# A change to a kernel

A Trainium2 kernel in Tile for eight cores. Each change is traced through the code before it is run; then its result is given, and at the end why.

## The inputs

From the reference program:

~~~python
D_MODEL = 1024
BATCH = 1
SEQ = 512
DEPTH = 1
CHUNK = 64
EPS = 1e-6
D_MIX = D_MODEL
ATT_HEADS = 8
ATT_KV_HEADS = 2
ATT_HEAD_DIM = 64
ATT_REP = ATT_HEADS // ATT_KV_HEADS
WINDOW = 128
WIN_CHUNKS = WINDOW // CHUNK
ATT_WIDTH = ATT_HEADS * ATT_HEAD_DIM
KV_WIDTH = ATT_KV_HEADS * ATT_HEAD_DIM
SGU_WIDTH = D_MIX - ATT_WIDTH
SGU_GROUPS = 4
SGU_GROUP_DIM = SGU_WIDTH // SGU_GROUPS
SGU_LEN = 128
IN_WIDTH = ATT_WIDTH + 2 * KV_WIDTH + 2 * SGU_WIDTH
PEER_HEADS = 8
N_KEYS = 128
N_EXPERTS = N_KEYS * N_KEYS
PEER_TOPK = 16
D_KEY = 256
D_HALF = D_KEY // 2
PEER_TOKEN_BLOCK = 128
kernel_name = "hybrid_swa_sink_gmlp_peer_block"
_drawn_inputs = setup_float32
def setup_float32(seed: int = 0) -> dict:
    key = jax.random.key(0)
    ks = jax.random.split(key, 20)
    D = D_MODEL
    nrm = lambda k, shape, s: jax.random.normal(k, shape, jnp.float32) * s
    gain = lambda k: 1.0 + nrm(k, (DEPTH, D), 0.05)
    return {
        "x": nrm(ks[0], (BATCH, SEQ, D), 1.0),
        "c": nrm(ks[1], (BATCH, D), 1.0),
        "w_ada": nrm(ks[2], (DEPTH, D, 6 * D), 0.5 * D ** -0.5),
        "b_ada": nrm(ks[3], (DEPTH, 6 * D), 0.01),
        "g_pre_mix": gain(ks[4]),
        "g_post_mix": gain(ks[5]),
        "g_pre_ffn": gain(ks[6]),
        "g_post_ffn": gain(ks[7]),
        "w_in": nrm(ks[8], (DEPTH, D, IN_WIDTH), D ** -0.5),
        "attn_sinks": nrm(ks[9], (DEPTH, ATT_HEADS), 1.0),
        "sgu_norm": 1.0 + nrm(ks[10], (DEPTH, SGU_WIDTH), 0.05),
        "sgu_w": nrm(ks[11], (DEPTH, SGU_GROUPS, SGU_LEN, SGU_LEN), SGU_LEN ** -0.5),
        "sgu_b": 1.0 + nrm(ks[12], (DEPTH, SGU_GROUPS, SGU_LEN), 0.1),
        "w_out": nrm(ks[13], (DEPTH, D_MIX, D), D_MIX ** -0.5),
        "peer_query": nrm(ks[14], (DEPTH, D, PEER_HEADS * D_KEY), D ** -0.5),
        "peer_keys": nrm(ks[15], (DEPTH, PEER_HEADS, 2, N_KEYS, D_HALF), D_HALF ** -0.5),
        "peer_down": nrm(ks[16], (DEPTH, N_EXPERTS, D), D ** -0.5),
        "peer_up": nrm(ks[17], (DEPTH, N_EXPERTS, D), D ** -0.5),
    }
def setup_float32(seed=0):
    import zlib
    import numpy as np
    out = dict(_drawn_inputs(seed))
    spreads = {}
    factors = {'g_post_ffn': 4.136, 'attn_sinks': 4.288}
    for name, (base, spread) in spreads.items():
        noise = np.random.default_rng([zlib.crc32(name.encode()), seed]).standard_normal(out[name].shape)
        drawn = base * np.exp(spread * noise) if base else spread * noise
        out[name] = __import__('jax').numpy.asarray(drawn.astype(out[name].dtype))
    for name, factor in factors.items():
        out[name] = (out[name] * factor).astype(out[name].dtype)
    return out
def setup_inputs():
    return {k: jnp.asarray(v).astype(jnp.bfloat16) for k, v in setup_float32(0).items()}
~~~

## The kernel

This version passes the check below. Parts that the changes do not touch are left out, as marked.

~~~python
import numpy as np
import ml_dtypes
from contextlib import ExitStack
import concourse.bass as bass
import concourse.tile as tile
from concourse import mybir
F32 = mybir.dt.float32
BF = mybir.dt.bfloat16
F16 = mybir.dt.float16
I32 = mybir.dt.int32
ACT = mybir.ActivationFunctionType
ALU = mybir.AluOpType
AX = mybir.AxisListType
ET = mybir.EngineType
CORES = ("core_a", "core_b", "hbm")
GROUPS = [list(range(8))]
EPS = 1e-6
MAGIC = 8388608.0
NLE = "natural_log_exp_and_others"
def input_shard_spec():
    return {
        "sgu_w": (None, None, "hbm", None),
        "sgu_b": (None, None, "hbm"),
        "peer_query": (None, None, CORES),
        "peer_keys": (None, CORES, None, None, None),
        "peer_down": (None, CORES, None),
        "peer_up": (None, CORES, None),
    }
def kernel(tc, ins, outs):
# ... lines 30 to 42 left out
    blk_d = nc.inline_tensor(blk_np, name="blk_c")
    sy, sc, gp, ve, te = nc.sync, nc.scalar, nc.gpsimd, nc.vector, nc.tensor
    pid = gp.partition_id()
    spid = sy.partition_id()
    with ExitStack() as stack:
        cst = stack.enter_context(tc.tile_pool(name="cst", bufs=1))
        psum = stack.enter_context(tc.tile_pool(name="psum", bufs=8, space=bass.MemoryType.PSUM))
        stack.enter_context(tc.manual_schedule(engines={ET.PE, ET.DVE, ET.Activation, ET.Pool, ET.SP}))
        def ps(name, dt=F32):
            return psum.tile([128, 512 if dt == F32 else 1024], dt, tag="ps", name=name)
        def T(pool, name, shape, dt, **kw):
            return pool.tile(shape, dt, name=name, **kw)
        downT = T(cst, "downT", [128, 8, 2048], BF)
        wq = T(cst, "wq", [128, 8, 256], BF)
        keysT = T(cst, "keysT", [128, 2, 128], BF)
        HK = (3, 5)
        hall = [T(cst, f"hall{hf}", [128, 8, HK[hf], 64], BF) for hf in range(2)]
        lall = T(cst, "lall", [128, 8, 8, 64], BF)
        ident = T(cst, "ident", [128, 128], F32)
        identb = T(cst, "identb", [128, 128], BF)
        ident16 = T(cst, "ident16", [128, 128], F16)
        iotab = T(cst, "iotab", [128, 128], BF)
        iotai = T(cst, "iotai", [128, 128], I32)
        selb = T(cst, "selb", [128, 4, 64], BF)
# ... lines 67 to 71 left out
        modall = T(cst, "modall", [128, 48], F32)
        modc = T(cst, "modc", [128, 48], F32)
        pc = T(cst, "pc", [128, 84], F32)
        scr = T(cst, "scr", [1, 8], F32)
        scrb = T(cst, "scrb", [1, 8], BF)
        gg2 = T(cst, "gg2", [128, 8], F32)
        x1T = T(cst, "x1T", [128, 8, 64], F32)
        h2h = [T(cst, f"h2h{hf}", [128, HK[hf], 64], BF) for hf in range(2)]
        h2l = T(cst, "h2l", [128, 8, 64], BF)
        x1f = T(cst, "x1f", [128, 3, 128], F32)
        ggf = T(cst, "ggf", [128, 128], F32)
        ggl = T(cst, "ggl", [64, 256], F32)
        fs = ExitStack()
        fr = fs.enter_context(tc.tile_pool(name="front", bufs=1))
# ... lines 86 to 88 left out
        ADA = ((0, 3), (24, 2), (40, 1))
        w_ada = [T(cst if e == 2 else fr, f"w_ada{e}", [128, 8, n * 128], BF) for e, (_, n) in enumerate(ADA)]
        wi_sv = T(fr, "wi_sv", [128, 8, 512], BF)
        wi_su = T(fr, "wi_su", [128, 8, 512], BF)
# ... lines 93 to 99 left out
        wo = ins["w_out"][0]
        def load_ada(e):
            c0, n = ADA[e]
            for k0 in (0, 4):
                sy.dma_start(out=w_ada[e][:, k0:k0 + 4, :],
                             in_=wa[:, k0:k0 + 4, bass.ds(spid * (n * 128) + c0 * 128, n * 128)])
        def load_wi(w, k0, k1, c0, c1):
            sy.dma_start(out=w[:, k0:k1, :], in_=wi[:, k0:k1, c0:c1])
        load_wi(wi_sv, 0, 4, 1280, 1792)
        wsn = T(fr, "wsn", [64, 4, 128], BF)
        wsr = T(fr, "wsr", [64, 4, 128], BF)
        sgw = ins["sgu_w"][0].rearrange("g i j -> i g j")
        sy.dma_start(out=wsr[:], in_=sgw)
        load_ada(0)
        load_wi(wi_sv, 4, 8, 1280, 1792)
        sy.dma_start(out=flags[:], in_=flags_d[bass.ds(spid, 1), :, :].rearrange("o p f -> (o p) f"))
        gains = ("g_pre_mix", "g_post_mix", "g_pre_ffn", "g_post_ffn")
        for i in (0, 1):
            sy.dma_start(out=prow[i * 8:i * 8 + 8, :], in_=col(ins[gains[i]][0]))
        load_wi(wi_qkv, 0, 3, 0, 768)
        dns = []
        def load_down(*parts):
            for i in parts:
                if i % 2 == 0:
                    dns.append(T(cst, f"dn{i // 2}", [128, 2, 1024], BF, tag="dn", bufs=5))
                sy.dma_start(out=dns[i // 2][:, i % 2, :], in_=ins["peer_down"][0, i * 128:i * 128 + 128, :])
        sc.dma_start(out=crow[:], in_=col(ins["c"][0]))
        sc.dma_start(out=prow[36:84, :], in_=col(ins["b_ada"][0]))
        sc.dma_start(out=prow[32:36, :], in_=col(ins["sgu_norm"][0]))
        for i in (2, 3):
            sc.dma_start(out=prow[i * 8:i * 8 + 8, :], in_=col(ins[gains[i]][0]))
        gp.dma_start(out=xt[64:128, :], in_=ins["x"][0, bass.ds(pid * 64, 64), :])
        gp.dma_start(out=xt[0:64, :], in_=ins["x"][0, bass.ds(((pid + 7) % 8) * 64, 64), :])
        gp.iota(iotai[:], [[1, 128]], base=0, channel_multiplier=0)
        iotap = T(fr, "iotap", [128, 1], I32)
        gp.iota(iotap[:], [[1, 1]], base=0, channel_multiplier=1)
        bB = T(fr, "bB", [128, 4, 64], F32)
        brow = T(fr, "brow", [1, 4, 64], BF)
        gp.dma_start(out=brow[:], in_=ins["sgu_b"][0:1])
# ... lines 139 to 151 left out
        sc.preload_act_table_set(NLE)
        def warm(n):
            pj = ps("pj")
            for _ in range(n):
                te.matmul(pj[:], onesb[:], junk[:], start=True, stop=True)
# ... lines 157 to 176 left out
        ve.tensor_copy(iotab[:], iotai[:])
        def mod_local(e):
            n = ADA[e][1]
            pm = ps("pm")
            pm3 = pm[:, 0:2 * n].rearrange("p (j e) -> p j e", e=2)
            for j in range(n):
                for k in range(8):
                    te.matmul(pm3[:, j, :], w_ada[e][:, k, j * 128:j * 128 + 128], cb[:, k, :],
                              start=(k == 0), stop=(k == 7))
            return pm3
        def mod_send(e, pm3):
            c0, n = ADA[e]
            ve.tensor_reduce(modl[e][:], pm3[:], AX.X, ALU.add)
            if e < 2:
                sy.dma_start(out=scr[:, e:e + 1], in_=modl[e][0:1, 0:1])
            dst = modall[:, c0:c0 + 8 * n].rearrange("p (r j) -> p r j", r=8)
            with tc.collective(replica_groups=GROUPS, shared_outs=[dst], sems=1, stream=f"mod{e}") as cc:
                inc = cc.remote_dma_broadcast_einops(dst, modl[e][:], remote_sem=cc.sems[0],
                                                     repeat="R p f -> S p R f")
                cc.wait_inc(cc.sems[0], inc, acquire=[dst])
        def mod_add(e):
            c0, n = ADA[e]
            s = slice(c0, c0 + 8 * n)
            ve.tensor_tensor(modc[:, s], modall[:, s], pc[:, 36 + c0:36 + c0 + 8 * n], ALU.add)
        ssx = T(fr, "ssx", [128, 4], F32)
        sqj = T(fr, "sqj", [128, 1024], BF)
        sc.activation(sqj[:], xt[:], ACT.Square, accum_out=ssx[:, 0:1])
        sc.activation(ssx[:, 1:2], ssx[:, 0:1], ACT.Ln, scale=1.0 / 1024, bias=epsT[:])
        sc.activation(ssx[:, 2:3], ssx[:, 1:2], ACT.Exp, scale=-0.5)
        pxT = ps("pxT", BF)
        pxT3 = pxT[:].rearrange("p (k t) -> p k t", k=8)
        for k in range(8):
            te.transpose(pxT3[:, k, :], xt[:, k * 128:k * 128 + 128], identb[:])
        pm0 = mod_local(0)
        dg = T(fr, "dg", [128, 128], F32)
        ve.tensor_scalar(dg[:], ident[:], ssx[:, 2:3], None, ALU.mult)
        mod_send(0, pm0)
        load_wi(wi_qkv, 3, 6, 0, 768)
        load_wi(wi_qkv, 6, 8, 0, 768)
        sy.dma_start(out=wi_su[:], in_=wi[:, :, 768:1280])
        load_ada(1)
        for n0, n1 in ((0, 512), (512, 768), (768, 1024)):
            sy.dma_start(out=w_out[:, 4:8, n0:n1], in_=wo[512:1024, n0:n1].rearrange("(g p) n -> p g n", p=128))
            for b in range(2):
                sy.dma_start(out=w_out[64 * b:64 * b + 64, 0:4, n0:n1],
                             in_=wo[256 * b:256 * b + 256, n0:n1].rearrange("(i c) n -> c i n", c=64))
        prs = ps("prs")
        te.matmul(prs[:, 0:128], onesf[:], dg[:], start=True, stop=True)
        pp2 = ps("pp2", BF)
        te.transpose(pp2[:, 0:84], prow[:], identb[0:84, 0:84])
        sc.copy(pc[:], pp2[:, 0:84])
        rsB = T(fr, "rsB", [128, 128], F32)
        ve.tensor_copy(rsB[:], prs[:, 0:128])
        xnT = T(fr, "xnT", [128, 8, 128], F32)
        ve.tensor_tensor(xnT[:], pxT3[:], rsB[:].unsqueeze(1).broadcast_to([128, 8, 128]), ALU.mult)
        sc.preload_act_table(ACT.Gelu)
        warm(6)
        mod_add(0)
        gs1 = T(fr, "gs1", [128, 8], F32)
        ve.scalar_tensor_tensor(gs1[:], modc[:, 8:16], 1.0, pc[:, 0:8], ALU.add, ALU.mult)
# ... lines 237 to 240 left out
        for k in range(8):
            if k in (2, 5, 7):
                sc.activation(h1[:, k, :], xnT[:, k, :], ACT.Identity, bias=modc[:, k:k + 1], scale=gs1[:, k:k + 1])
            else:
                ve.tensor_scalar(h1[:, k, :], xnT[:, k, :], gs1[:, k:k + 1], modc[:, k:k + 1], ALU.mult, ALU.add)
        xT = T(fr, "xT", [128, 8, 64], F32)
        sc.copy(xT[:], pxT3[:, :, 64:128])
# ... lines 248 to 251 left out
        ve.scalar_tensor_tensor(wsn[:, :, 64:128], wsr[:, :, 0:64], flags[0:64, 2:3], wsn[:, :, 64:128],
                                ALU.mult, ALU.add)
        ve.tensor_scalar(mrow[:, :, 0:64], mrow[:, :, 64:128], flags[0:1, 1:2], None, ALU.add)
        sink = T(fr, "sink", [128, 4], F32)
        ve.tensor_copy(sink[:], sinkb[:])
        nsink = T(fr, "nsink", [128, 4], F32)
        ve.tensor_scalar(nsink[:], sinkb[:], -1.0, None, ALU.mult)
        def proj_tok(dst, w):
            for k in range(8):
                te.matmul(dst, h1[:, k, :], w(k), start=(k == 0), stop=(k == 7))
        def proj_col(dst, w, t0):
            for k in range(8):
                te.matmul(dst, w(k), h1[:, k, t0:128], start=(k == 0), stop=(k == 7))
        state = {"i": 0}
        pds = {}
        def dtrans(n):
            for _ in range(n):
                i1 = state["i"]
                if i1 >= 16:
                    return
                state["i"] += 1
                pd = pds[i1] = ps("pd", BF)
                for k in range(8):
                    te.transpose(pd[:, k * 128:k * 128 + 128], dns[i1 // 2][:, i1 % 2, k * 128:k * 128 + 128],
                                 identb[:])
        def dcopy(i1, eng):
            dst = downT[:, :, i1 * 128:i1 * 128 + 128]
            src = pds.pop(i1)[:].rearrange("p (k e) -> p k e", k=8)
            if eng is sc:
                sc.copy(dst, src)
            else:
                ve.tensor_copy(dst, src)
        psv = ps("psv")
        proj_tok(psv[:], lambda k: wi_sv[:, k, :])
# ... lines 286 to 296 left out
        KS = ((0, 6), (6, 8))
# ... lines 298 to 354 left out
        mixed = T(fr, "mixed", [128, 4, 64], F32)
        for g in range(4):
            ve.scalar_tensor_tensor(mixed[:, g, :], pmx[:, g * 64:g * 64 + 64], pc[:, 32 + g:33 + g],
                                    bB[:, g, :], ALU.mult, ALU.add)
        mod_send(1, pm1)
        ch = ExitStack()
        cch = ch.enter_context(tc.collective(replica_groups=GROUPS, sems=3, stream="h2",
                                             shared_outs=[hall[0][:], hall[1][:], lall[:]]))
        load_down(*range(9))
        s3 = T(fr, "s3", [128, 64], F32)
        ve.tensor_copy(s3[:], px3[:, 0:64])
        ve.tensor_tensor(am[:, 6, :], am[:, 3, :], am[:, 5, :], ALU.add)
        ve.reciprocal(am[:, 7, :], am[:, 6, :])
        pn = T(fr, "pn", [128, 4, 128], F16)
        for i in range(4):
            ve.tensor_scalar(pn[:, i, :], pe[:, i, :], am[:, 7, i:i + 1], None, ALU.mult)
        uT = T(fr, "uT", [128, 4, 64], F32)
        sc.activation(uT[:], psu3[:], ACT.Gelu)
# ... lines 373 to 378 left out
        PT = T(fr, "PT", [128, 2, 4, 64], F16)
# ... lines 380 to 386 left out
        warm(1)
        ve.tensor_copy(cat[:, 0:4, :], pO[:, 0:256].rearrange("p (i q) -> p i q", i=4))
        bc8 = lambda ap: ap.unsqueeze(2).broadcast_to([128, ap.shape[1], 64])
        bct = lambda ap, n: ap.unsqueeze(1).broadcast_to([128, n, 64])
        H = (slice(0, HK[0]), slice(HK[0], 8))
        rst = T(fr, "rst", [128, 6, 64], F32)
        comb = T(fr, "comb", [128, 8, 3, 64], BF)
        mixg = T(fr, "mixg", [128, 8, 64], F32)
        mg2 = T(fr, "mg2", [128, 8, 64], F32)
        xg2 = T(fr, "xg2", [128, 8, 64], F32)
        tmp = T(fr, "tmp", [128, 8, 64], F32)
        tmp2 = T(fr, "tmp2", [128, 8, 64], F32)
        h2 = T(fr, "h2", [128, 8, 64], F32)
        gxT = T(fr, "gxT", [128, 8, 64], F32)
        gp.tensor_tensor(gxT[:], xT[:], bc8(gg1[:]), ALU.mult)
        pss1 = ps("pss1")
        for n0, n1 in ((0, 4), (4, 6), (6, 8)):
            pmix = ps("pmix")
            for n in range(n0, n1):
# ... lines 406 to 410 left out
            ve.tensor_tensor(mixg[:, h], pmix3[:], bc8(gg1[:, h]), ALU.mult)
            ve.tensor_tensor(comb[:, h, 2, :], pmix3[:], gxT[:, h], ALU.mult)
            sc.activation(comb[:, h, 1, :], mixg[:, h], ACT.Square)
            sc.activation(comb[:, h, 0, :], pmix3[:], ACT.Square)
        for k in range(8):
            te.matmul(pss1[:, 0:192], onesb[:], comb[:, k].rearrange("p v t -> p (v t)"), start=(k == 0), stop=(k == 7))
# ... lines 417 to 425 left out
        sc.activation(r1, r1, ACT.Exp, scale=-0.5)
# ... lines 427 to 434 left out
        sc.activation(r2, r2, ACT.Exp, scale=-0.5)
        for i1 in range(1, 9):
            dcopy(i1, sc)
        def gather(dst, src, i):
            inc = cch.remote_dma_broadcast_einops(
                dst[:].rearrange("p r k t -> p r (k t)"), src.rearrange("p k t -> p (k t)"),
                remote_sem=cch.sems[i], repeat="R p f -> S p R f")
            cch.wait_inc(cch.sems[i], inc, acquire=[dst[:]])
        for hf in range(2):
            h = H[hf]
            ve.tensor_tensor(tmp[:, h], mg2[:, h], bct(r1, HK[hf]), ALU.mult)
            ve.tensor_tensor(tmp[:, h], tmp[:, h], xg2[:, h], ALU.add)
            ve.tensor_tensor(tmp2[:, h], tmp[:, h], bct(r2, HK[hf]), ALU.mult)
            ve.tensor_tensor(h2h[hf][:], tmp2[:, h], bc8(sh2[:, h]), ALU.add)
            gather(hall[hf], h2h[hf][:], hf)
            if hf == 0:
                sy.dma_start(out=scrb[:, 2:3], in_=h2h[0][0:1, 0, 0:1])
                load_down(9)
        sy.dma_start(out=scrb[:, 0:1], in_=h2h[1][0:1, 0, 0:1])
        sy.dma_start(out=keysn[:], in_=ins["peer_keys"][0, 0].rearrange("q n d -> n q d"))
        sy.dma_start(out=wq[:], in_=ins["peer_query"][0].rearrange("(k p) n -> p k n", p=128))
        for hf in range(2):
            ve.tensor_tensor(h2[:, H[hf]], tmp2[:, H[hf]], bc8(sh2[:, H[hf]]), ALU.add)
            ve.tensor_tensor(h2l[:, H[hf]], h2[:, H[hf]], h2h[hf][:], ALU.subtract)
        gather(lall, h2l[:], 2)
        ch.close()
        sy.dma_start(out=scrb[:, 1:2], in_=lall[0:1, 0, 0, 0:1])
        load_ada(2)
        load_down(*range(10, 16))
        for hf in range(2):
            h = H[hf]
            ve.tensor_tensor(tmp[:, h], mixg[:, h], bct(r1, HK[hf]), ALU.mult)
            ve.tensor_tensor(x1T[:, h], tmp[:, h], xT[:, h], ALU.add)
        x1p = T(cst, "x1p", [128, 4, 16, 8], F32)
        ve.tensor_copy(x1p[:].rearrange("p m j c -> p c m j"), x1T[:].rearrange("p c (m j) -> p c m j", m=4))
        fs.close()
        bk = stack.enter_context(tc.tile_pool(name="back", bufs=1))
        up = T(bk, "up", [128, 16, 1024], BF)
        ga = T(bk, "ga", [128, 16, 512], BF)
        for hh in range(4):
            sy.dma_start(out=up[:, hh * 4:hh * 4 + 4, :],
                         in_=ins["peer_up"][0, hh * 512:hh * 512 + 512, :].rearrange("(a p) d -> p a d", p=128))
        sy.dma_start(out=selb[:], in_=sel_d[:, :].rearrange("p (c q) -> p c q", c=4))
        sy.dma_start(out=blk[:], in_=blk_d[:, :])
        def a_part(pa, i1, hf):
            for k in range(HK[hf]):
                te.matmul(pa[:].rearrange("p (r t) -> p r t", r=8),
                          downT[:, hf * HK[0] + k, i1 * 128:i1 * 128 + 128], hall[hf][:, :, k, :],
                          start=(hf == 0 and k == 0), stop=(hf == 1 and k == HK[1] - 1))
        pas = []
        def a_tile(i1):
            pa = pas[i1] if i1 < len(pas) else ps("pa")
            if i1 >= len(pas):
                a_part(pa, i1, 0)
            a_part(pa, i1, 1)
            sc.activation(ga[:, i1, :], pa[:], ACT.Gelu)
        sc.preload_act_table(ACT.Gelu)
        pas += [ps("pa") for _ in range(4)]
        for i1 in range(4):
            a_part(pas[i1], i1, 0)
        for i1 in range(3):
            a_part(pas[i1], i1, 1)
            sc.activation(ga[:, i1, :], pas[i1][:], ACT.Gelu)
        pkt = ps("pkt", BF)
        for j in range(2):
            te.transpose(pkt[:, j * 128:j * 128 + 128], keysn[:, j, :], identb[:])
        ve.tensor_copy(keysT[:], pkt[:, 0:256].rearrange("p (a n) -> p a n", a=2))
        def a_next(i1):
            nxt = state["i"]
            dtrans(1)
            a_tile(i1)
            if nxt < 16:
                dcopy(nxt, sc)
        qh = T(bk, "qh", [128, 2, 512], BF)
        ql = T(bk, "ql", [128, 2, 512], BF)
        pqs = [ps("pqq") for _ in range(2)]
        for e, hf in ((0, 0), (0, 1), (1, 0), (1, 1)):
            for k in range(8):
                hx = lall[:, :, k, :] if e else (hall[0][:, :, k, :] if k < HK[0] else hall[1][:, :, k - HK[0], :])
                te.matmul(pqs[hf][:].rearrange("p (r t) -> p r t", r=8), wq[:, k, hf * 128:hf * 128 + 128],
                          hx, start=(e == 0 and k == 0), stop=(e == 1 and k == 7))
        for hf in range(2):
            sc.copy(qh[:, hf, :], pqs[hf][:])
            ve.tensor_tensor(ql[:, hf, :], pqs[hf][:], qh[:, hf, :], ALU.subtract)
        sp = T(bk, "sp", [128, 4, 2, 128], F32, tag="act", bufs=2)
        L = T(bk, "L", [128, 2, 4, 2, 16], F32)
        sp2 = T(bk, "sp2", [128, 4, 2, 128], F32, tag="act", bufs=2)
        for hf in range(2):
            if hf:
                a_next(3)
            pss = ps("pss")
            for tt in range(4):
                for e, q in enumerate((qh, ql)):
                    te.matmul(pss[:, tt * 128:tt * 128 + 128], q[:, hf, tt * 128:tt * 128 + 128], keysT[:, hf, :],
                              start=(e == 0), stop=(e == 1))
            ve.scalar_tensor_tensor(sp[:, :, hf, :].bitcast(I32),
# ... lines 531 to 558 left out
        dlt = T(bk, "dlt", [128, 4, 50], F32)
        ve.tensor_tensor(dlt[:], cnd[:, 0], b50(cnd[:, 0, :, 0:1]), ALU.subtract)
        px1 = ps("px1")
        for m in range(3):
            te.transpose(px1[:, m * 128:m * 128 + 128], x1p[:, m].rearrange("p j c -> p (j c)"), ident[:])
        sc.copy(x1f[:], px1[:, 0:384].rearrange("p (m d) -> p m d", m=3))
        a_next(4)
        sc.preload_act_table_set(NLE)
        ex = T(bk, "ex", [128, 4, 50], F32)
        sc.activation(ex[:], dlt[:], ACT.Exp)
        sc.preload_act_table(ACT.Gelu)
        top = T(bk, "top", [128, 4, 16], F32)
        cr = T(bk, "cr", [128, 4, 50], F32)
# ... lines 572 to 583 left out
        Z = T(bk, "Z", [128, 2, 4], F32)
# ... lines 585 to 589 left out
        K = T(bk, "K", [128, 4, 16], F32)
# ... lines 591 to 602 left out
        ve.tensor_tensor(g0[:], K[:], ci[:], ALU.subtract)
        ve.tensor_scalar(cint[:, 0], ci[:], -1.0, None, ALU.add)
        ve.tensor_scalar(g0[:], g0[:], -1.0 / 64, 32.0 / 31, ALU.add, ALU.mult)
        ve.tensor_scalar(cint[:, 1], cint[:, 0], 7, None, ALU.logical_shift_right)
        ve.tensor_scalar(cint[:, 2], cint[:, 0], 127, None, ALU.bitwise_and)
        ve.tensor_tensor(sel3[:, :, 2, :], g0[:], Z[:, 1, :].unsqueeze(2).broadcast_to([128, 4, 16]), ALU.mult)
        ve.tensor_copy(sel3[:, :, 0:2, :].rearrange("p t v j -> p v t j"), cint[:, 1:3])
        a_next(5)
        a_next(6)
        a_next(7)
        a_next(8)
        pT = ps("pT")
        for tt in range(4):
            te.matmul(pT[0:48, tt * 128:tt * 128 + 128], sel3[:, tt].rearrange("p v j -> p (v j)"), identb[:],
                      start=True, stop=True)
        pks = T(bk, "pks", [48, 512], BF)
        ve.tensor_copy(pks[:], pT[0:48, :])
        pkr = T(bk, "pkr", [128, 3, 64], BF)
        with tc.collective(replica_groups=GROUPS, shared_outs=[pkr[:]], sems=1, stream="pk") as cc:
            inc = cc.remote_dma_broadcast_einops(pkr[:], pks[:], remote_sem=cc.sems[0],
                                                 rearrange="R (v j) (S t) -> S (R j) v t", sizes={"j": 16})
            cc.wait_inc(cc.sems[0], inc, acquire=[pkr[:]])
        grecv = []
        iota16 = T(bk, "iota16", [128, 128, 16], BF)
        gp.tensor_copy(iota16[:], iotab[:].unsqueeze(2).broadcast_to([128, 128, 16]))
        ohs = {}
        def hots(m):
            o2 = T(cst, f"o2_{m}", [128, 128, 16], BF, tag="dn", bufs=5)
            o1 = T(cst, f"o1_{m}", [128, 128, 16], BF, tag="dn", bufs=5)
            pick = lambda v: pkr[:, v, m * 16:m * 16 + 16].unsqueeze(1).broadcast_to([128, 128, 16])
            ve.tensor_tensor(o2[:], iota16[:], pick(1), ALU.is_equal)
            ve.tensor_tensor(o1[:], iota16[:], pick(0), ALU.is_equal)
            ve.tensor_tensor(o1[:], o1[:], pick(2), ALU.mult)
            ohs[m] = (o1, o2)
        def gates(m):
            gs = T(bk, f"gs{m}", [128, 128, 16], BF, tag="gs", bufs=2)
            gr = T(bk, f"gr{m}", [128, 8, 16, 16], BF)
            for t4 in range(4):
                pg = ps("pg")
                o1, o2 = ohs[m]
                for tt in range(4):
                    t = t4 * 4 + tt
                    te.matmul(pg[:, tt * 128:tt * 128 + 128], o2[:, :, t], o1[:, :, t], start=True, stop=True)
                sc.copy(gs[:, :, t4 * 4:t4 * 4 + 4].rearrange("p i t -> p t i"),
                        pg[:].rearrange("p (t i) -> p t i", t=4))
            with tc.collective(replica_groups=GROUPS, shared_outs=[gr[:]], sems=1, stream=f"g{m}") as cc:
                inc = cc.remote_dma_broadcast_einops(
                    gr[:].rearrange("p r i t -> p r (i t)"), gs[:].rearrange("p (s i) t -> p s (i t)", s=8),
                    remote_sem=cc.sems[0], rearrange="R p S f -> S p R f")
                cc.wait_inc(cc.sems[0], inc, acquire=[gr[:]])
            grecv.append(gr)
        yrecvs = []
        def acts(m):
            act = T(bk, f"act{m}", [128, 16, 8, 16], BF, tag="act", bufs=2)
            for i0, i2 in ((0, 12), (12, 16)) if m == 0 else ((0, 16),):
                ve.tensor_tensor(
                    act[:, i0:i2], ga[:, i0:i2].rearrange("p i (r t) -> p i r t", r=8)[:, :, :, m * 16:m * 16 + 16],
                    grecv[m][:, :, i0:i2].rearrange("p r i t -> p i r t"), ALU.mult)
            return act
        def y_tile(m, act, n0, n1, ysend, mid, eng=sc):
            py = ps("py")
            for i1 in range(16):
                te.matmul(py[:, 0:n1 - n0], act[:, i1].rearrange("p r t -> p (r t)"), up[:, i1, n0:n1],
                          start=(i1 == 0), stop=(i1 == 15))
                if i1 in mid:
                    mid[i1]()
            if eng is sc:
                sc.copy(ysend[:, n0:n1], py[:, 0:n1 - n0])
            else:
                ve.tensor_copy(ysend[:, n0:n1], py[:, 0:n1 - n0])
        def y_send(m, ysend, n0, n1):
            if m < 3:
                dst, src, pat = yrecvs[m][:], ysend[:], "R (S j) (c n) -> S (j c) R n"
            else:
                dst, src, pat = yrecvs[m][:, n0:n1], ysend[:, n0:n1], "R (S j) n -> S (R j) n"
            if m < 3:
                with tc.collective(replica_groups=GROUPS, shared_outs=[dst], sems=1, stream=f"y{m}") as cc:
                    inc = cc.remote_dma_broadcast_einops(dst, src, remote_sem=cc.sems[0], rearrange=pat, sizes={"c": 8})
                    cc.wait_inc(cc.sems[0], inc, acquire=[dst])
            else:
                cc, sem = lay["cc"], lay["cc"].sems[n0 > 0]
                inc = cc.remote_dma_broadcast_einops(dst, src, remote_sem=sem, rearrange=pat)
                cc.wait_inc(sem, inc, acquire=[dst])
        fsd = {}
        lay = {}
        def late():
            pxl = lay["x"] = ps("pxl")
            pgl = ps("pgl")
            for h in range(2):
                for dst, src in ((pgl, gge[:]), (pxl, x1p[:, 3])):
                    src4 = src.rearrange("p j (c h) -> p h j c", h=2)[:, h]
                    tmpc = T(bk, f"tc{h}{len(lay)}", [128, 64], F32, tag="tc", bufs=4)
                    lay[(h, len(lay))] = tmpc
                    ve.tensor_copy(tmpc[:].rearrange("p (j c) -> p j c", j=16), src4)
                    te.transpose(dst[0:64, h * 128:h * 128 + 128], tmpc[:], ident[:])
            sc.copy(ggl[:], pgl[0:64, 0:256])
        def final_a(m):
            yrecv = yrecvs[m]
            fsm = T(bk, f"fsm{m}", [128, 4], F32)
            if m < 3:
                yo = T(bk, f"yo{m}", [128, 128], F32, tag="yo", bufs=1)[:]
                ve.tensor_reduce(yo, yrecv[:].rearrange("p r n -> p n r"), AX.X, ALU.add)
                np_, gf = 128, ggf
            else:
                yo = ps("po")[0:64, 0:256]
                for c in range(4):
                    te.matmul(yo, selb[:, c, :], yrecv[:, c * 256:c * 256 + 256], start=(c == 0), stop=(c == 3))
                    if c == 2:
                        late()
                np_, gf = 64, ggl
            w = yo.shape[1]
            ysq = T(bk, f"ysq{m}", [np_, w], F32, tag=f"ysq{np_}", bufs=1)
            sc.activation(ysq[:], yo, ACT.Square, accum_out=fsm[0:np_, 0:1])
            fy = T(bk, f"fy{m}", [np_, w], F32, tag=f"fy{np_}", bufs=1)
            ve.tensor_tensor(fy[:], yo, gf[:], ALU.mult)
            fsd[m] = (fsm, fy)
        def final_b(m):
            fsm, fy = fsd[m]
            nb = 8 if m < 3 else 4
            n, w = 16 * nb, 1024 // nb
            pss_ = ps("pss_")
            te.matmul(pss_[0:n, 0:1], blk[0:n, 0:128] if m < 3 else blk[0:64, 128:192], fsm[0:n, 0:1],
                      start=True, stop=True)
            sc.activation(fsm[0:n, 1:2], pss_[0:n, 0:1], ACT.Ln, scale=1.0 / 1024, bias=epsT[0:n, :])
            sc.activation(fsm[0:n, 2:3], fsm[0:n, 1:2], ACT.Exp, scale=-0.5)
            fin = T(bk, f"fin{m}", [n, w], BF, tag=f"fin{n}", bufs=2 if m < 3 else 1)
            ve.scalar_tensor_tensor(fin[:], fy[:], fsm[0:n, 2:3], x1f[:, m, :] if m < 3 else lay["x"][0:64, 0:256],
                                    ALU.mult, ALU.add)
            dst = out[0].rearrange("(r m j) (c d) -> m (j c) r d", m=4, j=16, c=nb)[m]
            if m < 3:
                fall = T(bk, f"fall{m}", [128, 8, 128], BF, tag="fall", bufs=2)
                with tc.collective(replica_groups=GROUPS, shared_outs=[fall[:]], sems=1, stream=f"f{m}") as cc:
                    inc = cc.remote_dma_broadcast_einops(fall[:], fin[:], remote_sem=cc.sems[0],
                                                         repeat="R p n -> S p R n")
                    cc.wait_inc(cc.sems[0], inc, acquire=[fall[:]])
                sy.dma_start(out=dst, in_=fall[:])
            else:
                cc, fall = lay["cc"], lay["fall"]
                for i in range(2):
                    s = slice(32 * i, 32 * i + 32)
                    inc = cc.remote_dma_broadcast_einops(fall[s], fin[s], remote_sem=cc.sems[2 + i],
                                                         repeat="R p n -> S p R n")
                    cc.wait_inc(cc.sems[2 + i], inc, acquire=[fall[s]])
                for i in range(2):
                    s = slice(32 * i, 32 * i + 32)
                    sy.dma_start(out=dst[s], in_=fall[s])
                lay["block"].close()
        hots(0)
        pm2 = mod_local(2)
        a_next(9)
        a_next(10)
        hots(1)
        mod_send(2, pm2)
        a_next(11)
        gates(0)
        hots(2)
        a_next(12)
        a_next(13)
        gates(1)
        hots(3)
        a_next(14)
        gates(2)
        a_next(15)
        act = acts(0)
        sc.preload_act_table_set(NLE)
        nxt = None
        for m in range(4):
            ysend = T(bk, f"ysend{m}", [128, 1024], BF, tag="ysend", bufs=2)
            yrecvs.append(T(bk, f"yrecv{m}", [128, 1024] if m == 3 else [128, 8, 128], BF, tag="yrecv", bufs=2))
            if m < 3:
                nxt = acts(m + 1)
            if m == 0:
                mod_add(2)
                ve.tensor_tensor(gg2[:], modc[:, 40:48], pc[:, 24:32], ALU.mult)
                gge = T(cst, "gge", [128, 16, 8], F32)
                ve.tensor_copy(gge[:], gg2[:].unsqueeze(1).broadcast_to([128, 16, 8]))
            mid = {11: lambda: final_a(m - 1), 15: lambda: final_b(m - 1)} if m else {}
            y_tile(m, act, 0, 512, ysend, mid)
            if m == 0:
                gates(3)
# ... lines 783 to 785 left out
            if m < 3:
                y_tile(m, act, 512, 1024, ysend, {})
                y_send(m, ysend, 0, 1024)
            else:
                lay["fall"] = T(bk, "fall3", [128, 8, 256], BF, tag="gs", bufs=2)
                lay["block"] = ExitStack()
                lay["cc"] = lay["block"].enter_context(tc.collective(
                    replica_groups=GROUPS, sems=4, stream="end",
                    shared_outs=[yrecvs[3][:], lay["fall"][0:64]]))
                y_tile(m, act, 512, 768, ysend, {})
                y_send(m, ysend, 0, 768)
                y_tile(m, act, 768, 896, ysend, {}, ve)
                y_tile(m, act, 896, 1024, ysend, {})
                y_send(m, ysend, 768, 1024)
            act = nxt
        final_a(3)
        final_b(3)
~~~

## The check

Each version is built for the chip and then run in the instruction-level simulator with its race detector on. The run must end, and the outputs must be finite and agree with the reference within bounds. A version can fail by a data race, a semaphore race, a deadlock, NaN or inf, wrong values, a read of memory that it has not written, or a refusal by the build. The simulator fills memory that was never written with NaN and refuses most reads of bytes that still belong to an earlier tile. Tile gives a tile its slot at its first write; tiles of one tag take their slots in the order in which the code first writes them, while other ready work may be reordered; a deadlock over slots is found when the kernel is built. The race detector takes semaphore waits and drains, with what follows from them, as order. Queue order serves between TensorE's matmuls and transposes, except in the row-tile case below; on another engine it does not order a compute instruction's write after an earlier compute instruction's read, whatever the distance. It also counts as data races, when nothing orders them, two engines on one PSUM bank and 32-partition quadrant, reads included; two matmuls from different row tiles of one tiling mode into one bank and quadrant; and two Pool instructions in which different Q7 cores both read or both write the same 16 partitions, the cores being counted from each operand's start partition. A wait on an engine's compute instruction covers its earlier compute instructions. Most reads of SBUF or PSUM bytes last written under another tensor's name are refused, padding included.

## Change 1, to the kernel above

~~~diff
--- before.py
+++ after.py
@@ -57,7 +57,10 @@
         keysT = T(cst, "keysT", [128, 2, 128], BF)
         HK = (3, 5)
         hall = [T(cst, f"hall{hf}", [128, 8, HK[hf], 64], BF) for hf in range(2)]
-        lall = T(cst, "lall", [128, 8, 8, 64], BF)
+        lall = [T(cst, f"lall{e}", [128, 8, 4, 64], BF, tag=f"g{e}", bufs=1) for e in range(2)]
+        hallP = [T(cst, f"hallP{e}", [128, 8, 4, 64], BF, tag=f"g{2 + e}", bufs=1) for e in range(2)]
+        h2 = T(cst, "h2", [128, 8, 64], F32)
+        h2P = T(cst, "h2P", [128, 8, 64], BF)
         ident = T(cst, "ident", [128, 128], F32)
         identb = T(cst, "identb", [128, 128], BF)
         ident16 = T(cst, "ident16", [128, 128], F16)
@@ -75,7 +78,6 @@
         scr = T(cst, "scr", [1, 8], F32)
         scrb = T(cst, "scrb", [1, 8], BF)
         gg2 = T(cst, "gg2", [128, 8], F32)
-        x1T = T(cst, "x1T", [128, 8, 64], F32)
         h2h = [T(cst, f"h2h{hf}", [128, HK[hf], 64], BF) for hf in range(2)]
         h2l = T(cst, "h2l", [128, 8, 64], BF)
         x1f = T(cst, "x1f", [128, 3, 128], F32)
@@ -118,6 +120,13 @@
             sy.dma_start(out=prow[i * 8:i * 8 + 8, :], in_=col(ins[gains[i]][0]))
         load_wi(wi_qkv, 0, 3, 0, 768)
         dns = []
+        def load_blocks(i, n):
+            if i % 2 == 0:
+                dns.append(T(cst, f"dn{i // 2}", [128, 2, 1024], BF, tag="dn", bufs=5))
+            dst = dns[i // 2][:, i % 2:i % 2 + n, :].rearrange("p h (a d) -> p (h a) d", a=4)
+            src = ins["peer_down"][0, i * 128:i * 128 + n * 128, :].rearrange("(b i) d -> i b d", i=32)
+            for q in range(4):
+                sy.dma_start(out=dst[32 * q:32 * q + 32], in_=src[:, :, 256 * q:256 * q + 256])
         def load_down(*parts):
             for i in parts:
                 if i % 2 == 0:
@@ -199,7 +208,7 @@
             s = slice(c0, c0 + 8 * n)
             ve.tensor_tensor(modc[:, s], modall[:, s], pc[:, 36 + c0:36 + c0 + 8 * n], ALU.add)
         ssx = T(fr, "ssx", [128, 4], F32)
-        sqj = T(fr, "sqj", [128, 1024], BF)
+        sqj = T(fr, "sqj", [128, 1024], BF, tag="t2", bufs=1)
         sc.activation(sqj[:], xt[:], ACT.Square, accum_out=ssx[:, 0:1])
         sc.activation(ssx[:, 1:2], ssx[:, 0:1], ACT.Ln, scale=1.0 / 1024, bias=epsT[:])
         sc.activation(ssx[:, 2:3], ssx[:, 1:2], ACT.Exp, scale=-0.5)
@@ -227,7 +236,7 @@
         sc.copy(pc[:], pp2[:, 0:84])
         rsB = T(fr, "rsB", [128, 128], F32)
         ve.tensor_copy(rsB[:], prs[:, 0:128])
-        xnT = T(fr, "xnT", [128, 8, 128], F32)
+        xnT = T(fr, "xnT", [128, 8, 128], F32, tag="t4", bufs=1)
         ve.tensor_tensor(xnT[:], pxT3[:], rsB[:].unsqueeze(1).broadcast_to([128, 8, 128]), ALU.mult)
         sc.preload_act_table(ACT.Gelu)
         warm(6)
@@ -267,13 +276,15 @@
         def dtrans(n):
             for _ in range(n):
                 i1 = state["i"]
-                if i1 >= 16:
-                    return
                 state["i"] += 1
                 pd = pds[i1] = ps("pd", BF)
                 for k in range(8):
                     te.transpose(pd[:, k * 128:k * 128 + 128], dns[i1 // 2][:, i1 % 2, k * 128:k * 128 + 128],
                                  identb[:])
+        def dblocks(*tiles):
+            for i1 in tiles:
+                ve.transpose(downT[:, :, i1 * 128:i1 * 128 + 128].rearrange("p k (a i) -> p a k i", a=4),
+                             dns[i1 // 2][:, i1 % 2, :].rearrange("p (a k j) -> p a k j", a=4, k=8))
         def dcopy(i1, eng):
             dst = downT[:, :, i1 * 128:i1 * 128 + 128]
             src = pds.pop(i1)[:].rearrange("p (k e) -> p k e", k=8)
@@ -358,8 +369,8 @@
                                     bB[:, g, :], ALU.mult, ALU.add)
         mod_send(1, pm1)
         ch = ExitStack()
-        cch = ch.enter_context(tc.collective(replica_groups=GROUPS, sems=3, stream="h2",
-                                             shared_outs=[hall[0][:], hall[1][:], lall[:]]))
+        cch = ch.enter_context(tc.collective(replica_groups=GROUPS, sems=6, stream="h2",
+                                             shared_outs=[t[:] for t in hall + lall + hallP]))
         load_down(*range(9))
         s3 = T(fr, "s3", [128, 64], F32)
         ve.tensor_copy(s3[:], px3[:, 0:64])
@@ -390,13 +401,13 @@
         bct = lambda ap, n: ap.unsqueeze(1).broadcast_to([128, n, 64])
         H = (slice(0, HK[0]), slice(HK[0], 8))
         rst = T(fr, "rst", [128, 6, 64], F32)
-        comb = T(fr, "comb", [128, 8, 3, 64], BF)
+        comb = T(fr, "comb", [128, 8, 3, 64], BF, tag="t4", bufs=1)
         mixg = T(fr, "mixg", [128, 8, 64], F32)
         mg2 = T(fr, "mg2", [128, 8, 64], F32)
         xg2 = T(fr, "xg2", [128, 8, 64], F32)
-        tmp = T(fr, "tmp", [128, 8, 64], F32)
+        tmp = T(fr, "tmp", [128, 8, 64], F32, tag="t2", bufs=1)
         tmp2 = T(fr, "tmp2", [128, 8, 64], F32)
-        h2 = T(fr, "h2", [128, 8, 64], F32)
+        x1T = T(fr, "x1T", [128, 8, 64], F32)
         gxT = T(fr, "gxT", [128, 8, 64], F32)
         gp.tensor_tensor(gxT[:], xT[:], bc8(gg1[:]), ALU.mult)
         pss1 = ps("pss1")
@@ -449,18 +460,25 @@
             gather(hall[hf], h2h[hf][:], hf)
             if hf == 0:
                 sy.dma_start(out=scrb[:, 2:3], in_=h2h[0][0:1, 0, 0:1])
-                load_down(9)
+                load_blocks(9, 1)
         sy.dma_start(out=scrb[:, 0:1], in_=h2h[1][0:1, 0, 0:1])
         sy.dma_start(out=keysn[:], in_=ins["peer_keys"][0, 0].rearrange("q n d -> n q d"))
         sy.dma_start(out=wq[:], in_=ins["peer_query"][0].rearrange("(k p) n -> p k n", p=128))
         for hf in range(2):
             ve.tensor_tensor(h2[:, H[hf]], tmp2[:, H[hf]], bc8(sh2[:, H[hf]]), ALU.add)
             ve.tensor_tensor(h2l[:, H[hf]], h2[:, H[hf]], h2h[hf][:], ALU.subtract)
-        gather(lall, h2l[:], 2)
+        for i in (10, 12, 14):
+            load_blocks(i, 2)
+        for e in range(2):
+            gather(lall[e], h2l[:, 4 * e:4 * e + 4, :], 2 + e)
+        for q in range(4):
+            for a in range(4):
+                gp.tensor_copy(h2P[32 * q:32 * q + 32, a:8:4, :], h2[32 * a:32 * a + 32, 2 * q:2 * q + 2, :])
+        for e in range(2):
+            gather(hallP[e], h2P[:, 4 * e:4 * e + 4, :], 4 + e)
         ch.close()
-        sy.dma_start(out=scrb[:, 1:2], in_=lall[0:1, 0, 0, 0:1])
+        sy.dma_start(out=scrb[:, 1:2], in_=hallP[1][0:1, 0, 0, 0:1])
         load_ada(2)
-        load_down(*range(10, 16))
         for hf in range(2):
             h = H[hf]
             ve.tensor_tensor(tmp[:, h], mixg[:, h], bct(r1, HK[hf]), ALU.mult)
@@ -484,9 +502,14 @@
         pas = []
         def a_tile(i1):
             pa = pas[i1] if i1 < len(pas) else ps("pa")
-            if i1 >= len(pas):
+            if i1 >= len(pas) and i1 < 9:
                 a_part(pa, i1, 0)
-            a_part(pa, i1, 1)
+            if i1 < 9:
+                a_part(pa, i1, 1)
+            else:
+                for k in range(8):
+                    te.matmul(pa[:].rearrange("p (r t) -> p r t", r=8), downT[:, k, i1 * 128:i1 * 128 + 128],
+                              hallP[k // 4][:, :, k % 4, :], start=(k == 0), stop=(k == 7))
             sc.activation(ga[:, i1, :], pa[:], ACT.Gelu)
         sc.preload_act_table(ACT.Gelu)
         pas += [ps("pa") for _ in range(4)]
@@ -495,22 +518,18 @@
         for i1 in range(3):
             a_part(pas[i1], i1, 1)
             sc.activation(ga[:, i1, :], pas[i1][:], ACT.Gelu)
+        dblocks(9, 10, 11)
         pkt = ps("pkt", BF)
         for j in range(2):
             te.transpose(pkt[:, j * 128:j * 128 + 128], keysn[:, j, :], identb[:])
         ve.tensor_copy(keysT[:], pkt[:, 0:256].rearrange("p (a n) -> p a n", a=2))
-        def a_next(i1):
-            nxt = state["i"]
-            dtrans(1)
-            a_tile(i1)
-            if nxt < 16:
-                dcopy(nxt, sc)
+        dblocks(12, 13)
         qh = T(bk, "qh", [128, 2, 512], BF)
         ql = T(bk, "ql", [128, 2, 512], BF)
         pqs = [ps("pqq") for _ in range(2)]
         for e, hf in ((0, 0), (0, 1), (1, 0), (1, 1)):
             for k in range(8):
-                hx = lall[:, :, k, :] if e else (hall[0][:, :, k, :] if k < HK[0] else hall[1][:, :, k - HK[0], :])
+                hx = lall[k // 4][:, :, k % 4, :] if e else (hall[0][:, :, k, :] if k < HK[0] else hall[1][:, :, k - HK[0], :])
                 te.matmul(pqs[hf][:].rearrange("p (r t) -> p r t", r=8), wq[:, k, hf * 128:hf * 128 + 128],
                           hx, start=(e == 0 and k == 0), stop=(e == 1 and k == 7))
         for hf in range(2):
@@ -521,7 +540,7 @@
         sp2 = T(bk, "sp2", [128, 4, 2, 128], F32, tag="act", bufs=2)
         for hf in range(2):
             if hf:
-                a_next(3)
+                a_tile(3)
             pss = ps("pss")
             for tt in range(4):
                 for e, q in enumerate((qh, ql)):
@@ -562,7 +581,7 @@
         for m in range(3):
             te.transpose(px1[:, m * 128:m * 128 + 128], x1p[:, m].rearrange("p j c -> p (j c)"), ident[:])
         sc.copy(x1f[:], px1[:, 0:384].rearrange("p (m d) -> p m d", m=3))
-        a_next(4)
+        a_tile(4)
         sc.preload_act_table_set(NLE)
         ex = T(bk, "ex", [128, 4, 50], F32)
         sc.activation(ex[:], dlt[:], ACT.Exp)
@@ -607,10 +626,8 @@
         ve.tensor_scalar(cint[:, 2], cint[:, 0], 127, None, ALU.bitwise_and)
         ve.tensor_tensor(sel3[:, :, 2, :], g0[:], Z[:, 1, :].unsqueeze(2).broadcast_to([128, 4, 16]), ALU.mult)
         ve.tensor_copy(sel3[:, :, 0:2, :].rearrange("p t v j -> p v t j"), cint[:, 1:3])
-        a_next(5)
-        a_next(6)
-        a_next(7)
-        a_next(8)
+        for i1 in range(5, 11):
+            a_tile(i1)
         pT = ps("pT")
         for tt in range(4):
             te.matmul(pT[0:48, tt * 128:tt * 128 + 128], sel3[:, tt].rearrange("p v j -> p (v j)"), identb[:],
@@ -636,7 +653,7 @@
             ohs[m] = (o1, o2)
         def gates(m):
             gs = T(bk, f"gs{m}", [128, 128, 16], BF, tag="gs", bufs=2)
-            gr = T(bk, f"gr{m}", [128, 8, 16, 16], BF)
+            gr = T(cst, f"gr{m}", [128, 8, 16, 16], BF, tag=f"g{m}", bufs=1)
             for t4 in range(4):
                 pg = ps("pg")
                 o1, o2 = ohs[m]
@@ -652,13 +669,13 @@
                 cc.wait_inc(cc.sems[0], inc, acquire=[gr[:]])
             grecv.append(gr)
         yrecvs = []
-        def acts(m):
-            act = T(bk, f"act{m}", [128, 16, 8, 16], BF, tag="act", bufs=2)
-            for i0, i2 in ((0, 12), (12, 16)) if m == 0 else ((0, 16),):
-                ve.tensor_tensor(
-                    act[:, i0:i2], ga[:, i0:i2].rearrange("p i (r t) -> p i r t", r=8)[:, :, :, m * 16:m * 16 + 16],
-                    grecv[m][:, :, i0:i2].rearrange("p r i t -> p i r t"), ALU.mult)
-            return act
+        actt = {}
+        def acts(m, i0, i2):
+            if m not in actt:
+                actt[m] = T(bk, f"act{m}", [128, 16, 8, 16], BF, tag="act", bufs=2)
+            ve.tensor_tensor(
+                actt[m][:, i0:i2], ga[:, i0:i2].rearrange("p i (r t) -> p i r t", r=8)[:, :, :, m * 16:m * 16 + 16],
+                grecv[m][:, :, i0:i2].rearrange("p r i t -> p i r t"), ALU.mult)
         def y_tile(m, act, n0, n1, ysend, mid, eng=sc):
             py = ps("py")
             for i1 in range(16):
@@ -747,30 +764,30 @@
                     s = slice(32 * i, 32 * i + 32)
                     sy.dma_start(out=dst[s], in_=fall[s])
                 lay["block"].close()
+        dblocks(14, 15)
         hots(0)
         pm2 = mod_local(2)
-        a_next(9)
-        a_next(10)
+        a_tile(11)
+        a_tile(12)
         hots(1)
         mod_send(2, pm2)
-        a_next(11)
+        a_tile(13)
         gates(0)
         hots(2)
-        a_next(12)
-        a_next(13)
+        a_tile(14)
         gates(1)
+        acts(0, 0, 14)
         hots(3)
-        a_next(14)
+        a_tile(15)
+        acts(0, 14, 16)
         gates(2)
-        a_next(15)
-        act = acts(0)
         sc.preload_act_table_set(NLE)
-        nxt = None
         for m in range(4):
+            act = actt[m]
             ysend = T(bk, f"ysend{m}", [128, 1024], BF, tag="ysend", bufs=2)
             yrecvs.append(T(bk, f"yrecv{m}", [128, 1024] if m == 3 else [128, 8, 128], BF, tag="yrecv", bufs=2))
             if m < 3:
-                nxt = acts(m + 1)
+                acts(m + 1, 0, 16)
             if m == 0:
                 mod_add(2)
                 ve.tensor_tensor(gg2[:], modc[:, 40:48], pc[:, 24:32], ALU.mult)
@@ -797,6 +814,5 @@
                 y_tile(m, act, 768, 896, ysend, {}, ve)
                 y_tile(m, act, 896, 1024, ysend, {})
                 y_send(m, ysend, 768, 1024)
-            act = nxt
         final_a(3)
         final_b(3)
~~~

### Trace

1. The diff, in order.
- `lall` becomes two [128,8,4,64] tiles, tags `g0`, `g1`. `hallP` adds two, tags `g2`, `g3`. `h2` moves to `cst`, and `h2P` is new.
- `x1T` leaves `cst` for `fr`.
- `load_blocks` is new: four DMAs per call into a `dn` tile.
- `sqj`/`tmp` share tag `t2`, and `xnT`/`comb` share `t4`, bufs=1.
- `dtrans` loses its guard; `dblocks` (VectorE transpose into `downT`) is new.
- The h2 collective has 6 semaphores and six shared outputs.
- `load_blocks(9,1)`, then 10, 12, 14 with n=2; 16 Pool copies fill `h2P`; four further gathers.
- `a_tile` uses `hallP` for i1>=9. `a_next` is gone.
- `gr{m}` moves to `cst`, tag `g{m}`. `acts` takes ranges. The tail is reordered.

2. Layout of the blocks. `src` is `"(b i) d -> i b d"` with i=32, so partition 32q+i, block b holds expert row 32b+i, columns 256q..256q+255. For n=1, dst is [128,4,256], cut to 32 partitions, and src is [32,4,256]. For n=2 both have 8 blocks. `dblocks` reads `"p (a k j) -> p a k j"`, with j=32, and writes `"p k (a i) -> p a k i"`. The Trainium skill's VectorE page says its transpose works on independent 32×32 blocks, so partition quadrant q stays. The result is downT[32q+j, k, 128·i1+32a+i] = row 32a+i, feature 256q+32k+j. That is a permuted contraction order, so the moving operand must match it.

3. Does `hallP` match? `h2` holds feature 128c+p at [p,c]. Feature 256q+32k+j is c=2q+k//4, p=32(k%4)+j. The copy sets `h2P[32q:32q+32, a:8:4, :]` from `h2[32a:32a+32, 2q:2q+2, :]`. First trip q=0,a=0: chunks 0,4 from c=0,1, partitions 0-31. Middle q=2,a=1: chunks 1,5 from c=4,5, partitions 32-63. Last q=3,a=3: chunks 3,7 from c=6,7, partitions 96-127. For k=5, q=2: c=4+1=5, p=32+j, which agrees. Gather e sends chunks 4e..4e+3, and `hallP[k // 4][:, :, k % 4, :]` undoes that. All 8 chunks and 128 partitions of `h2P` are written. Rounding from F32 `h2` to BF equals what `h2h` does with the same sum, so the values agree.

4. Pool copies: is Pool allowed, and do its cores collide? Operands are in SBUF, one input, starts at multiples of 32. Counting cores from each operand's start, core 0 takes the first 16 partitions and core 1 the next, in every one of the 16 copies; any 16 partitions therefore meet the same core throughout. The wide Pool operations differ: `gxT` has core 4 on partitions 64-79, where a copy has core 0. `gxT` feeds `comb`, which feeds `pss1`, from which the r factors, `tmp2` and `h2` come, so the first copy waits behind it (the middle lines are left out, but `comb` reads `gxT`). Afterwards, `iota16` is 128 wide. Before it stands the `pk` send, whose `pks` comes from TensorE after `a_tile(10)`, which read `hallP`, which arrived only after the `h2P` copies. Where the sends are issued from Pool, the hallP gather itself also waits for the copies. The printed lines do not name the issuing engine, so this is a residual risk.

5. Do all `downT` tiles exist before their use? The old `a_next(3)` through `a_next(9)` transposed tiles 9..15, so the count stands at 9 by then; tiles 1..8 are copied by the kept loop and tile 0 in left-out lines. `dblocks(9,10,11)` and `(12,13)` precede a_tile(9); `dblocks(14,15)` precedes a_tile(14). Removing the guard matters only for a call past 15, and no such call remains printed. Closed.

6. Slots of `dn`, five of 4096 bytes. dn0..dn4 hold 0..9; `load_blocks(9,1)` has i odd and reuses dns[4], half 1. dn5, dn6, dn7 take the slots of dn0, dn1, dn2, whose transposes come earlier. hots(0) takes dn3 and dn4 (last read by dblocks(9)); hots(1) takes dn5, dn6 (dblocks 10-13); hots(2) takes dn7 and o2_0, after dblocks(14,15) and gates(0). hots(3) takes o1_0 and o2_1, after gates(0) and gates(1). Each reader precedes the new writer in code order, so no cycle.

7. Is `gr{m}` overwritten by a peer while a core still reads the old tile? Sizes: 8·4·64·2 = 4096 and 8·16·16·2 = 4096. gr0 and gr1 follow `lall`, last read by the `pqs` matmuls. gr2 follows hallP[0], last read by a_tile(15), and `gates(2)` now comes after `a_tile(15)`. gr3 follows hallP[1], read also by the scrb DMA, and gates(3) is in the loop. `shared_outs=[gr[:]]` has each core signal readiness for that buffer after its own release, and peers wait for that signal. The release and that signal are what make this hold.

8. `acts`. `acts(0, 0, 14)` reads ga 0..13 and grecv[0]; a_tile(13) and gates(0) are earlier. `acts(0, 14, 16)` follows a_tile(15). act0 and act1 take the slots of sp and sp2. In the loop m=0 reads grecv[1], m=1 grecv[2], m=2 grecv[3], appended by gates(3) at m=0. act2 waits for y_tile(0), which is earlier. VectorE queue: acts(0,0,14) waits for gr0 from all peers, before hots(3); the peers' gates(0) need hots(0) and other work that comes before acts(0,0,14) in the code. No wait circle. The NLE table load stays after the last Gelu of `a_tile`.

9. Tags `t2`, `t4`. sqj 2048, tmp 2048; xnT 4096, comb 3072. sqj is never read in printed lines. xnT is last read by the h1 loop, before comb's first write; left-out lines could add a reader, but none printed does. comb's three variants are all written for every k before `te.matmul(pss1...`. x1T is read by the x1p copy before `fs.close()`.

10. PSUM. `a_tile` for i1>=9 forms one group, start at k=0, stop at k=7, in its own `ps` tile. The four `pas` tiles are consumed by 0..3, and fewer `pd` tiles are taken than before. Nothing new shares a bank.

11. Space and legality. Front phase: cst grows 8192+2048+1024-2048 = 9216 and fr shrinks by 2048+3072 = 5120, net about 4 KiB. Back phase: gr leaves 16384 bytes, net shrink. The total cannot be formed from the printed lines, but a rough sum of the named tiles lies below about 208 KiB. The transpose operands have three free dims with largest step 2048 elements, within 16 bits, and are BF in SBUF. Semaphore indices 0..5 fit sems=6. The scrb DMA reads one element of hallP[1] after its arrival.

12. Weighing. The riskiest new access is the reuse of hallP's slots by gr2 and gr3 under remote writes, closed by the slots' release and by the shared-output readiness. The permuted contraction agrees on both sides. What remains open is the Pool core ordering before `iota16`, the builder's view of the 4-D transpose, and the unformed space total; none shows a fault in the printed lines. The forecast is a pass.

Verdict before the run: it passes the check (chance of passing: 77 in 100).

### Result

The version passed the check.

## Why change 1 passed

A near version read memory that it had not written, or went out of bounds:

~~~text
concourse.bass_interp.WorkerFailure: Worker process crashed during simulation: 2 (exit code 1), 3 (exit code 1), 5 (exit code 1), 6 (exit code 1), 7 (exit code 1), 8 (exit code 1)
Worker 2 raised RuntimeError: Attempt to read data for sbuf tensor ga_867 (id: 114) accessed memory that's potentially conflicting with
- w_out_152 (line 54, id: 49)
(The other workers' errors are in this exception's `raised`, and on stderr.)
~~~

From that version to this one:

~~~diff
--- before.py
+++ after.py
@@ -670,11 +670,11 @@
             grecv.append(gr)
         yrecvs = []
-        def acts(m):
-            act = T(bk, f"act{m}", [128, 16, 8, 16], BF, tag="act", bufs=2)
-            for i0, i2 in ((0, 12), (12, 16)) if m == 0 else ((0, 16),):
-                ve.tensor_tensor(
-                    act[:, i0:i2], ga[:, i0:i2].rearrange("p i (r t) -> p i r t", r=8)[:, :, :, m * 16:m * 16 + 16],
-                    grecv[m][:, :, i0:i2].rearrange("p r i t -> p i r t"), ALU.mult)
-            return act
+        actt = {}
+        def acts(m, i0, i2):
+            if m not in actt:
+                actt[m] = T(bk, f"act{m}", [128, 16, 8, 16], BF, tag="act", bufs=2)
+            ve.tensor_tensor(
+                actt[m][:, i0:i2], ga[:, i0:i2].rearrange("p i (r t) -> p i r t", r=8)[:, :, :, m * 16:m * 16 + 16],
+                grecv[m][:, :, i0:i2].rearrange("p r i t -> p i r t"), ALU.mult)
         def y_tile(m, act, n0, n1, ysend, mid, eng=sc):
             py = ps("py")
@@ -777,15 +777,16 @@
         a_tile(14)
         gates(1)
-        act = acts(0)
+        acts(0, 0, 14)
         hots(3)
         a_tile(15)
+        acts(0, 14, 16)
         gates(2)
         sc.preload_act_table_set(NLE)
-        nxt = None
         for m in range(4):
+            act = actt[m]
             ysend = T(bk, f"ysend{m}", [128, 1024], BF, tag="ysend", bufs=2)
             yrecvs.append(T(bk, f"yrecv{m}", [128, 1024] if m == 3 else [128, 8, 128], BF, tag="yrecv", bufs=2))
             if m < 3:
-                nxt = acts(m + 1)
+                acts(m + 1, 0, 16)
             if m == 0:
                 mod_add(2)
@@ -814,5 +815,4 @@
                 y_tile(m, act, 896, 1024, ysend, {})
                 y_send(m, ysend, 768, 1024)
-            act = nxt
         final_a(3)
         final_b(3)
~~~

The easiest place to break is the read of `ga` by the gate products. From i1 = 3 on, column i1 of `ga` is written only by `sc.activation(ga[:, i1, :], pa[:], ACT.Gelu)` inside `a_tile(i1)`; columns 0 to 2 are written earlier, by the loop `for i1 in range(3):`. The new tail puts the first product before `a_tile(15)`, so that gate products start earlier. It stays right because that call is `acts(0, 0, 14)`, which reads `ga[:, 0:14]`, all written by `a_tile(13)` and earlier; `acts(0, 14, 16)` comes after `a_tile(15)`.

The near version had `act = acts(0)` at the same place, before `a_tile(15)`. Its second range, `(12, 16)`, reads `ga[:, 12:16]`, column 15 included, whose writer comes later in the code. Tile takes dependencies from the order in which the code makes accesses, so no wait could be made for it. `ga` lies in the `back` pool, opened after `fs.close()`, and column 15 still held bytes of the `front` phase. The message fits that: without naming the column, it reports a read of `ga_867` conflicting with `w_out_152`, a tile that is loaded before `fs.close()`. The rule is the check's: most reads of bytes last written under another tensor's name are refused.

On a chip. No chip run of this version is shown, and a pass in the simulator leaves that open.

The trace in hindsight. The forecast was right. Step 8 decided it: it matched `acts(0, 0, 14)` to columns 0..13 and `acts(0, 14, 16)` to `a_tile(15)`. Step 12 nevertheless named the reuse of hallP's slots as the riskiest access, a different place.

Step 6's slots agree with the code: with five slots and o2 written before o1 in each call, hots(2) takes those of dn7 and o2_0, and hots(3) those of o1_0 and o2_1.

Steps 4 and 9 leaned on left-out lines, and step 11 on a rough sum. The pass settles, for the simulator, the Pool core order before `iota16`, the builder's view of the transpose, and the space.

To carry over. When a consumer of a range of a tile is moved ahead of some of that tile's producers, list which indices each call reads and check that every one has its writer earlier in the code.
